# A change to a kernel

A Trainium2 kernel in raw Bass. Each change is traced through the code before it is run; then its result is given, and at the end why.

## The inputs

From the reference program:

~~~python
D_MODEL = 1024
BATCH = 1
SEQ = 512
DEPTH = 1
HEAD_DIM = 64
ATTN_WIDTH = D_MODEL // 2
N_ATTN_HEADS = ATTN_WIDTH // HEAD_DIM
N_KV_HEADS = 2
KV_WIDTH = N_KV_HEADS * HEAD_DIM
WINDOW = 128
BLOCK = 128
ROPE_THETA = 500000.0
ROTARY_DIM = HEAD_DIM // 4
POOL_WINDOWS = (2, 4, 8, 16)
N_POOL_GROUPS = len(POOL_WINDOWS)
POOL_WIDTH = D_MODEL // 2
POOL_GROUP_WIDTH = POOL_WIDTH // N_POOL_GROUPS
MIX_WIDTH = ATTN_WIDTH + POOL_WIDTH
IN_WIDTH = ATTN_WIDTH + 2 * KV_WIDTH + POOL_WIDTH
D_FF = 2816
EPS = 1e-6
DEPTH_2 = 2
CHUNK = 64
ROPE_THETA_2 = 10000.0
A_Q_HEADS = (D_MODEL // 2) // HEAD_DIM
A_KV_HEADS = A_Q_HEADS // 4
A_WINDOW = 128
A_PREV_CHUNKS = A_WINDOW // CHUNK
B_KEY_DIM = 128
B_VAL_DIM = 128
B_HEADS = (D_MODEL // 2) // B_VAL_DIM
B_BLOCK = 32
C_HEADS = D_MODEL // HEAD_DIM
C_PREV_CHUNKS = 8
REL_CLIP = 128
CONV_WIDTH = 3
A_Q_DIM = A_Q_HEADS * HEAD_DIM
A_KV_DIM = A_KV_HEADS * HEAD_DIM
B_QK_DIM = B_HEADS * B_KEY_DIM
B_V_DIM = B_HEADS * B_VAL_DIM
def setup_inputs(seed=0):
    out = dict(first_inputs(seed))
    for name, value in second_inputs(seed + 1).items():
        if name != "x":
            out[name + "_2"] = value
    return out
def setup_inputs(seed=0):
    import zlib
    import numpy as np
    out = dict(_drawn_inputs(seed))
    spreads = {}
    factors = {'sink_logits': 64.0, 'even_sinks_2': 64.0, 'hgrn_norm_w_2': 7.749, 'ffn_conv_b_2': 3.335}
    for name, (base, spread) in spreads.items():
        noise = np.random.default_rng([zlib.crc32(name.encode()), seed]).standard_normal(out[name].shape)
        drawn = base * np.exp(spread * noise) if base else spread * noise
        out[name] = jnp.asarray(drawn.astype(out[name].dtype))
    for name, factor in factors.items():
        out[name] = (out[name] * factor).astype(out[name].dtype)
    return out
~~~

## The kernel

This version passes the check below. Parts that the changes do not touch are left out, as marked.

~~~python
import concourse.bass as bass
import numpy as np
from concourse import mybir
from contextlib import ExitStack
# ... lines 5 to 10 stand in the diff
T = 512
D = 1024
KD = D // P
F = 2816
KF = F // P
NB = T // P
EPS = 1e-6
BIG = 1e30
HALF_TILES = (12, 10)
LAST_TILES = (8, 14)
HALF = T // 2
HALVED = ("down2", "out2", "down3", "out3", "down4")
HALF_TILE_COUNT = (1, KD, 1, KD, 1)
DOWNS, OUTS_HALVED = ("down2", "down3", "down4"), ("out2", "out3")
PAIR = 2 * KD * P
X_LOADS = 4
HGRN_BLOCK = 32
NHB = T // HGRN_BLOCK
POOL_WINDOWS = (2, 4, 8, 16)
PAD = 8
TAIL = 516
_VECS = [
    ("ffn1_norm", KD), ("mix_norm", KD), ("ffn2_norm", KD), ("final_norm", KD), ("norm_w_2", 8 * KD),
    ("ffn_conv_w_2", 2 * 3 * KF), ("ffn_conv_b_2", 2 * KF), ("pool_scale", 4), ("hgrn_norm_w_2", 4),
    ("hgrn_lb_logits_2", 8),
]
COL = {}
_c = 0
for _name, _n in _VECS:
    COL[_name] = _c
    _c += _n
NVEC = _c
class Stage:
    def __init__(self, name, kind, pairs, groups, evac, first=0, lead=0):
        self.name, self.kind, self.pairs, self.groups, self.evac = name, kind, pairs, groups, evac
        self.first, self.lead = first, lead
        self.woven = evac in ("stream", "split", "weave", "weave_add", "weave_hold")
# ... lines 48 to 61 left out
_q = _g = _p = 0
PAIR_TILES = []
for _s in STAGES:
    _s.q0, _s.g0, _s.p0 = _q, _g, _p
    _q += _s.pairs
    _g += _s.groups
    _p += sum(e % (2 * KD) > 0 for e in _s.tile_ends())
    PAIR_TILES += [2 * KD] * _s.pairs if _s.kind == "in" else list(HALF_TILES) * (KD - 1) + list(
        LAST_TILES if _s.name in DOWNS else HALF_TILES)
NPAIR = _q
BY = {s.name: s for s in STAGES}
for _n, _x, _r in (("up1", 0, 0), ("in1", 1, 1), ("up2", 2, 2), ("in2", 3, 4), ("up3", 4, 6), ("in3", 5, 8), ("up4", 6, 10)):
    BY[_n].x_index, BY[_n].stat = _x, _r
for _n, _x, _r, _v, _f in (("down1", 1, 1, "mix_norm", 0.5), ("out1", 2, 2, "ffn2_norm", 1.0), ("down2", None, 3, None, 0.5),
                           ("out2", None, 5, None, 1.0), ("down3", None, 7, None, 1.0), ("out3", None, 9, None, 1.0),
                           ("down4", None, 11, None, 1.0)):
    BY[_n].x_index, BY[_n].stat, BY[_n].next_norm, BY[_n].factor = _x, _r, (COL[_v] if _v else None), _f
NW = COL["norm_w_2"]
BARRIERS = {
    "down2": dict(kind="final", col=COL["final_norm"], next_col=NW + 0 * KD, x_index=3, stat=4, h0=0),
    "out2": dict(kind="post", col=NW + 1 * KD, next_col=NW + 2 * KD, x_index=4, stat=6, h0=8),
    "down3": dict(kind="post", col=NW + 3 * KD, next_col=NW + 4 * KD, x_index=5, stat=8, h0=16),
    "out3": dict(kind="post", col=NW + 5 * KD, next_col=NW + 6 * KD, x_index=6, stat=10, h0=24),
    "down4": dict(kind="post", col=NW + 7 * KD, next_col=None, x_index=None, stat=None, h0=32),
}
IN2_ORDER = [*range(10, 14), *range(18, 22), 14, 6, 15, 7, 16, 8, 17, 9, 4, 0, 1, 5, 2, 3]
IN1_ORDER = [6, 7, 8, 9, 4, 0, 1, 5, 2, 3]
IN3_ORDER = [t for c in range(KD) for t in (c, KD + c)]
IN3_STEPS = 12 * 2 * KD
WOVEN = (("in1", "out1"), ("in2", "out2"), ("in3", "out3"))
def pieces_at(first, second, step):
    pairs = first.pairs + second.pairs - int(second.name in HALVED)
    if step < 2 * KD or step >= 2 * KD * pairs or step % 4:
        return None
    return first.q0 + step // (2 * KD) + 1, step % (2 * KD) // 4
PIECED = [p[0] for a, b in WOVEN for g in range(2 * KD * (BY[a].pairs + BY[b].pairs))
# ... lines 98 to 104 stand in the diff
        eng.wait_ge(sem, count)
def chunk(t, m, width=T):
    if isinstance(m, int):
        return t[:, m * width:(m + 1) * width]
    return t[:, bass.ds(m * width, width)]
def column(t, c):
    return t[:, c:c + 1] if isinstance(c, int) else t[:, bass.ds(c, 1)]
def repeat(eng, n, body, first=0, last=0):
    first = min(first, n)
    last = min(last, n - first)
    for i in range(first):
        body(i)
    middle = n - first - last
    if middle == 1:
        body(first)
    elif middle > 1:
        with eng.Fori(first, n - last) as i:
            body(i)
    for i in range(n - last, n):
        body(i)
def build(nc, x_t, vecs, weights, mixer_consts, pool_tab, small_consts, pool_w, sinks, rel_bias, out_t, scratch, skew, stop=None):
    names = [s.name for s in STAGES]
    stages = STAGES if stop is None else STAGES[:names.index(stop) + 1]
    last_pair = stages[-1].q0 + stages[-1].pairs
    with ExitStack() as ctx:
        base = nc.sbuf_base
        place = [(base + 31) // 32 * 32]
        ROOM = T * 4
        def at(name, shape, dt, offset):
            return nc.alloc_sbuf_tensor_at(name, shape, dt, offset=offset)
        def new(name, words, dt=F32):
            t = at(name, [P, words], dt, place[0])
            place[0] += (words * 4 + 31) // 32 * 32
            return t
        def sem(name):
            return ctx.enter_context(nc.semaphore(name))
        act_at = place[0]
        act = new("act", 2 * KF * T, F32R)
        x_at = place[0]
        x_split = new("x_split", 2 * KD * T, F32R)
        h = new("h", KD * T)
# ... lines 146 to 156 stand in the diff
        vec = new("vec", NVEC)
# ... lines 158 to 163 stand in the diff
        proj = at("proj", [P, 24 * T], F32, act_at)
        mconst = at("mconst", [P, 3 * T], F32, act_at + 24 * ROOM)
        mix_hi = act[:, 28 * T:36 * T]
        mix_lo = act[:, 36 * T:44 * T]
        cos, sin = mconst[:, 0:T], mconst[:, T:2 * T]
        mask = mconst[:, 2 * T:2 * T + 384]
        perm = mconst[:, 2 * T + 384:3 * T]
        squares = at("squares", [P, KD * T], F32, act_at)
        open_hi = at("open_hi", [P, PAIR], F32R, act_at + 8 * ROOM)
        open_lo = at("open_lo", [P, PAIR], F32R, act_at + 12 * ROOM)
        y = at("y", [P, KD * T], F32, x_at)
        up_at = lambda n, words, k: at(n, [P, words], F32, act_at + k * ROOM)
        pool_at = act_at + 14 * ROOM
        pw = at("pw", [P, 4 * P], F32, pool_at)
        ptab = at("ptab", [P, 4 * TAIL], F32, pool_at + ROOM)
        csum = at("csum", [P, T + 1 + 2 * PAD], F32, pool_at + 6 * ROOM)
        pool_e = at("pool_e", [P, T + 1], F32, pool_at + 8 * ROOM)
        PLACE = [list(range(10)), [0, 1, 2, 3, 20, 21, 22, 23, 4, 16, 5, 17, 6, 18, 7, 19, 0, 8, 9, 1, 10, 11]]
        g_vtok = [up_at("g_vtok0", T, 10), up_at("g_vtok1", T, 2)]
        g_swap = [up_at("g_swap0", T, 11), up_at("g_swap1", T, 3)]
        EXPS_WIDTH = (T + 2, T)
        g_exps = [up_at("g_exps0", 4 * EXPS_WIDTH[0], 16), up_at("g_exps1", 4 * EXPS_WIDTH[1], 12)]
        g_turned = [[up_at("g_turned00", 2 * T, 12), up_at("g_turned01", 2 * T, 21)],
                    [up_at("g_turned10", 2 * T, 4), up_at("g_turned11", 2 * T, 6)]]
        hf, hv, hq, hg = (proj[:, k * T:(k + 4) * T] for k in (0, 4, 16, 20))
        hk, he, hc = up_at("hk", 4 * T, 4), up_at("he", 4 * T, 8), up_at("hc", 4 * T, 12)
        state = [up_at("state0", 4 * T, 28), up_at("state1", 4 * T, 36)]
        s_t, reset, o_norm, o_sq = sq, gated, gate, prod
        ring = up_at("ring", 6 * T, 0)
        v_tok = up_at("v_tok", 8 * T, 6)
        weigh = up_at("weigh", 4 * T, 14)
# ... lines 195 to 200 stand in the diff
        SCORE_BANK, TURN_BANK = 4, 6
        raw_landed = [sem(f"raw_landed{k}") for k in range(2)]
        x_landed = [sem(f"x_landed{k}") for k in range(X_LOADS + 1)]
        vec_landed = sem("vec_landed")
        small_landed = sem("small_landed")
        warm_clear = sem("warm_clear")
        first_landed = [sem(f"first_landed{j}") for j in range(X_LOADS)]
        first_hi = sem("first_hi")
        a_done, a_evac, a_sq, a_sum = sem("a_done"), sem("a_evac"), sem("a_sq"), sem("a_sum")
        a_ms, a_std, a_inv, a_spread = sem("a_ms"), sem("a_std"), sem("a_inv"), sem("a_spread")
        a_scaled, a_h, a_x_hi, a_x = sem("a_scaled"), sem("a_h"), sem("a_x_hi"), sem("a_x")
        last_hi, last_lo = sem("last_hi"), sem("last_lo")
        tile1_hi = sem("tile1_hi")
        opening_hi = sem("opening_hi")
        next_hi, next_lo = sem("next_hi"), sem("next_lo")
        tail_pool, tail_dve = sem("tail_pool"), sem("tail_dve")
        tail_pe, tail_act = sem("tail_pe"), sem("tail_act")
        first_lo = sem("first_lo")
        second_hi, second_lo = sem("second_hi"), sem("second_lo")
        hi_rounded = sem("hi_rounded")
        hi_piece = sem("hi_piece")
        lo_rounded = sem("lo_rounded")
        pair_done = sem("pair_done")
        evacuated = sem("evacuated")
        gate_ready = sem("gate_ready")
        gated_ready = sem("gated_ready")
        prod_ready = sem("prod_ready")
        prod_hi = sem("prod_hi")
        act_ready = sem("act_ready")
        u_ready = sem("u_ready")
        conv_a = sem("conv_a")
        conv_b = sem("conv_b")
        x_hi_ready = sem("x_hi_ready")
        x_ready = sem("x_ready")
        sq_ready = sem("sq_ready")
        ssum_ready = sem("ssum_ready")
        ms_ready = sem("ms_ready")
        std_ready = sem("std_ready")
        inv_ready = sem("inv_ready")
        spread = sem("spread")
        rstd_ready = sem("rstd_ready")
        h_ready = sem("h_ready")
        scaled_ready = sem("scaled_ready")
        mix_hi_ready = sem("mix_hi_ready")
        mix_ready = sem("mix_ready")
        out_landed = sem("out_landed")
        dve_step = sem("dve_step")
        pool_step = sem("pool_step")
        const_landed = sem("const_landed")
        tab_landed = sem("tab_landed")
        sink_landed = sem("sink_landed")
        far_ready = sem("far_ready")
        csum_done = sem("csum_done")
        csum_used = sem("csum_used")
        pool_diff = sem("pool_diff")
        pool_ps = sem("pool_ps")
        bias_landed = [sem(f"bias_landed{k}") for k in range(2)]
        part_done = sem("part_done")
        w_v_ps = sem("w_v_ps")
        w_v_done = sem("w_v_done")
        w_scores = sem("w_scores")
# ... lines 262 to 268 stand in the diff
        w_mix = sem("w_mix")
        g_rope_ps = sem("g_rope_ps")
        g_rope_read = sem("g_rope_read")
        rope_cos = sem("rope_cos")
        g_rope_done = sem("g_rope_done")
        g_swapped = sem("g_swapped")
        g_v_ps = sem("g_v_ps")
        g_v_done = sem("g_v_done")
        g_scores = sem("g_scores")
        g_max = sem("g_max")
        g_exped = sem("g_exped")
        g_normed = sem("g_normed")
        g_turned_ps = sem("g_turned_ps")
        g_copied = sem("g_copied")
        g_weighed = sem("g_weighed")
        bias_scaled = sem("bias_scaled")
        bias_ready = sem("bias_ready")
        table_landed = sem("table_landed")
        hg_sig = sem("hg_sig")
        hg_lb = sem("hg_lb")
        lb_ready = sem("lb_ready")
        hg_tb = sem("hg_tb")
        hg_f = sem("hg_f")
        hg_ln = sem("hg_ln")
        hg_cum = sem("hg_cum")
        hg_exp = sem("hg_exp")
        hg_diff = sem("hg_diff")
        hg_kend = sem("hg_kend")
        hg_q = sem("hg_q")
        hg_tp = sem("hg_tp")
        hg_ta = sem("hg_ta")
        hg_s_ps = sem("hg_s_ps")
        hg_s = sem("hg_s")
        hg_u_ps = sem("hg_u_ps")
        hg_state = sem("hg_state")
        hg_o = sem("hg_o")
# ... lines 305 to 318 left out
        def pool_gpsimd(eng):
            for g, w in enumerate(POOL_WINDOWS):
# ... lines 321 to 339 left out
                    eng.wait_ge(table_landed, 64)
                    eng.wait_ge(const_landed, 48)
                if hd >= 4:
                    eng.wait_ge(w_max, 8 * (hd // 2 - 1))
                eng.dma_start(own, skewed(hd)).then_inc(bias_landed[hd % 2], 16)
                eng.wait_ge(bias_landed[hd % 2], 16 * (hd // 2 + 1))
                eng.tensor_scalar(own, own, 8.0, None, ALU.mult).then_inc(bias_scaled, 1)
                eng.wait_ge(bias_scaled, hd + 1)
                eng.tensor_tensor(own[:, 3 * P:T], own[:, 3 * P:T], mask3[:, :], ALU.add).then_inc(bias_ready, 1)
        IN3, OUT3 = BY["in3"], BY["out3"]
        def split_block(st, g):
            if g <= st.first * KD:
                i, k = divmod(g - 1, st.first)
                return i, k, k == st.first - 1
            i, k = divmod(g - 1 - st.first * KD, KD - st.first)
            return KD + i, st.first + k, k == KD - st.first - 1
        def wait_tile(eng, st, i):
            ends = st.tile_ends()
            if ends[i] % (2 * KD) == 0:
                eng.wait_ge(pair_done, st.q0 + ends[i] // (2 * KD))
            else:
                eng.wait_ge(part_done, st.p0 + sum(e % (2 * KD) > 0 for e in ends[:i + 1]))
        PARTS = ((0, 1), (2,), (3,))
        NPARTS = len(PARTS)
        STEPS = KD * NPARTS
        def blocks_of(u):
            c, s = divmod(u, NPARTS)
            own, at_ = [], 0
            for n in PARTS[s]:
                own.append((n, at_, (n + 1) * P))
                at_ += (n + 1) * P
            return c, s, own, at_
        def rows_up_to(u):
            c, s = divmod(u, NPARTS)
            return 2 * (NB * c + PARTS[s][0])
        def pair_bank(c):
# ... lines 376 to 381 stand in the diff
            return slice(2 * (u % 4) + hh, 2 * (u % 4) + hh + n)
# ... lines 383 to 398 stand in the diff
                    pe.wait_ge(w_v_done, KD)
                if s == 0:
                    pe.wait_ge(evacuated, IN3.g0 + 2 * c + 2)
                if i >= 1:
                    pe.wait_ge(w_max, rows_up_to(i))
                ks = (2 * c + 1) % 6 * T
                for n, at_, w in own:
                    qs = 2 * c % 6 * T + n * P
                    for hh in range(2):
                        rows = slice(64 * hh, 64 * hh + 64)
# ... lines 409 to 415 stand in the diff
                if s == 0 and c >= 2:
                    pe.wait_ge(w_mix, c - 1)
                for n, at_, w in own:
                    for j in range(n + 1):
                        for hh in range(2):
                            vc = (c // 4 * NB + j) * T + c % 4 * P + 64 * hh
                            ins = pe.matmul(pair_bank(c)[64 * hh:64 * hh + 64, n * P:(n + 1) * P], v_tok[:, vc:vc + 64],
# ... lines 423 to 437 stand in the diff
            if 0 <= i < STEPS:
                c, s, own, _ = blocks_of(i)
                for part, (n, at_, w) in enumerate(own):
                    for hh in range(2):
                        eng.wait_ge(w_max, rows_up_to(i) + 2 * part + hh + 1)
                        eng.activation(weigh_at(i, hh)[:, at_:at_ + w], weigh_at(i, hh)[:, at_:at_ + w], ACT.Exp,
                                       bias=NEG[:, part_col(i, part, hh)], scale=-1.0,
                                       accum_out=ROW[:, part_col(i, part, hh)]).then_inc(w_probs, 1)
# ... lines 446 to 460 stand in the diff
                for part, (n, at_, w) in enumerate(own):
                    for hh in range(2):
                        if s == 0 and part == 0:
                            eng.wait_ge(bias_ready, 2 * c + hh + 1)
                        off = (NB - 1 - n) * P
                        bias = chunk(biases, c % 2 * 2 + hh)
# ... lines 467 to 473 stand in the diff
        GPARTS = (((0, 3), (1,), (2,)), ((0, 1), (2,), (3,)))
        GSTEPS = [4 * len(p) for p in GPARTS]
        def grouped_blocks(a, u):
            c, s = divmod(u, len(GPARTS[a]))
            own, at_, keys = [], 0, 0
            for n in GPARTS[a][s]:
                lo, hi = max(0, n - ATTENTIONS[a]["back"]), min(NB - 1, n + ATTENTIONS[a]["ahead"])
                own.append((n, lo, hi, at_, (hi - lo + 1) * P))
                at_ += (hi - lo + 1) * P + 1
                keys += hi - lo + 1
            return c, s, own, keys
        def grouped_rows(a, u):
            c, s = divmod(u, len(GPARTS[a]))
            return 2 * (4 * NB * a + NB * c + sum(len(p) for p in GPARTS[a][:s]))
        def grouped_col(u, part=0, hh=0, n=1):
            return slice(4 * (u % 4) + 2 * part + hh, 4 * (u % 4) + 2 * part + hh + n)
        INS, OUTS = (BY["in1"], BY["in2"]), (BY["out1"], BY["out2"])
        KEYS = [st.groups - 6 for st in INS]
        VALUES = [k + 3 for k in KEYS]
        ROPED = [[k, k + 1, k + 2, k + 4, k + 5] for k in KEYS]
        def tile_at(a, j):
            return chunk(proj, PLACE[a][j])
        def exps_at(a, u, hh):
            return chunk(g_exps[a], u % 2 * 2 + hh, EXPS_WIDTH[a])
        def g_turned_at(a, u):
            return g_turned[a][u % 2][:, :].rearrange("p (a t) -> p a t", a=2)
        def grouped_pe(pe, a, i):
            u0 = a * GSTEPS[0]
            u = i - 2
            if 0 <= u < GSTEPS[a]:
                c, s, own, _ = grouped_blocks(a, u)
                pe.wait_ge(g_normed, u0 + u + 1)
                if u >= 1:
                    pe.wait_ge(g_copied, u0 + u)
                for hh in range(2):
                    to = 0
                    for n, lo, hi, at_, w in own:
                        for j in range(hi - lo + 1):
                            ins = pe.transpose(bank(TURN_BANK + hh)[:, to:to + P], exps_at(a, u, hh)[:, at_ + j * P:at_ + (j + 1) * P], ident)
                            to += P
                ins.then_inc(g_turned_ps, 1)
            if 0 <= i < GSTEPS[a]:
                c, s, own, _ = grouped_blocks(a, i)
# ... lines 517 to 521 left out
                to = 0
                for n, lo, hi, at_, w in own:
                    for hh in range(2):
                        rows = slice(64 * hh, 64 * hh + 64)
                        keys = tile_at(a, KEYS[a]) if hh == c // 2 else g_swap[a]
                        ins = pe.matmul(bank(SCORE_BANK + hh)[:, to:to + w], tile_at(a, ROPED[a][1 + c])[rows, n * P:(n + 1) * P],
                                        keys[rows, lo * P:(hi + 1) * P], start=True, stop=True)
                    to += w
                ins.then_inc(g_scores, 1)
            u = i - 3
            if 0 <= u < GSTEPS[a]:
                c, s, own, _ = grouped_blocks(a, u)
# ... lines 534 to 538 left out
                to = 0
                for n, lo, hi, at_, w in own:
                    for j in range(hi - lo + 1):
                        vc = (lo + j) * P + 64 * (c // 2)
                        for hh in range(2):
                            ins = pe.matmul(pair_bank(c)[64 * hh:64 * hh + 64, n * P:(n + 1) * P], g_vtok[a][:, vc:vc + 64],
                                            g_turned_at(a, u)[:, hh, to:to + P], start=j == 0, stop=j == hi - lo)
                        to += P
                ins.then_inc(g_weighed, 1)
        def mixed_at(a, i):
            c, s = divmod(i - len(GPARTS[a]) - 3, len(GPARTS[a]))
            return c if s == 0 and 0 <= c < 4 else None
        def grouped_act(eng, a, i):
            u0 = a * GSTEPS[0]
            u = i - 2
            if 0 <= u < GSTEPS[a]:
# ... lines 555 to 558 left out
                both = bank(TURN_BANK, 2).rearrange("p (a t) -> p a t", a=2)
                eng.activation(g_turned_at(a, u)[:, :, 0:w], both[:, :, 0:w], ACT.Copy).then_inc(g_copied, 1)
            c = mixed_at(a, i)
            if c is not None:
                eng.wait_ge(g_weighed, u0 + len(GPARTS[a]) * (c + 1))
                eng.activation(chunk(mix_hi, c), pair_bank(c), ACT.Copy).then_inc(mix_hi_ready, 1)
            if 0 <= i < GSTEPS[a]:
                c, s, own, _ = grouped_blocks(a, i)
                for part, (n, lo, hi, at_, w) in enumerate(own):
                    for hh in range(2):
                        eng.wait_ge(g_max, grouped_rows(a, i) + 2 * part + hh + 1)
                        p = exps_at(a, i, hh)[:, at_:at_ + w + 1]
                        eng.activation(p, p, ACT.Exp, bias=NEG[:, grouped_col(i, part, hh)], scale=-1.0,
                                       accum_out=ROW[:, grouped_col(i, part, hh)]).then_inc(g_exped, 1)
        def grouped_dve(eng, a, i, link):
            u0 = a * GSTEPS[0]
            u = i - 1
            if 0 <= u < GSTEPS[a]:
                c, s, own, _ = grouped_blocks(a, u)
# ... lines 578 to 580 left out
                for part, (n, lo, hi, at_, w) in enumerate(own):
                    for hh in range(2):
                        p = exps_at(a, u, hh)[:, at_:at_ + w]
                        ins = eng.tensor_scalar(p, p, INV[:, grouped_col(u, part, hh)], None, ALU.mult)
                ins.then_inc(g_normed, 1)
            if 0 <= i < GSTEPS[a]:
                c, s, own, _ = grouped_blocks(a, i)
                eng.wait_ge(g_scores, u0 + i + 1)
                to = 0
                for part, (n, lo, hi, at_, w) in enumerate(own):
                    for hh in range(2):
                        k = 8 * a + 2 * c + hh
                        eng.tensor_copy(exps_at(a, i, hh)[:, at_ + w:at_ + w + 1], neg_sink[:, k:k + 1])
                        eng.tensor_tensor_reduce(out=exps_at(a, i, hh)[:, at_:at_ + w], in0=bank(SCORE_BANK + hh)[:, to:to + w],
                                                 in1=key_bias(n, lo, hi - lo + 1), scale=-0.125, scalar=neg_sink[:, k:k + 1],
                                                 op0=ALU.add, op1=ALU.min, accum_out=NEG[:, grouped_col(i, part, hh)]).then_inc(g_max, 1)
                    to += w
# ... lines 598 to 628 left out
        def hgrn_pe(pe, g):
            hd, e = divmod(g - 64, 2 * KD)
            if 0 <= hd < 4 and e == 6:
# ... lines 632 to 634 left out
                for n in range(NB):
                    ins = pe.transpose(bank(O_BANK)[:, n * P:(n + 1) * P], chunk(hf, hd)[:, n * P:(n + 1) * P], ident)
                ins.then_inc(hg_tp, 1)
            if 0 <= hd < 4 and e == 12:
# ... lines 639 to 642 left out
                for n in range(NB):
                    ins = pe.transpose(bank(O_BANK)[:, n * P:(n + 1) * P], chunk(hv, hd)[:, n * P:(n + 1) * P], ident)
                ins.then_inc(hg_tp, 1)
            if 0 <= hd < 4 and e == 14:
# ... lines 647 to 649 left out
                for b in range(NHB - 1):
                    n, r = divmod(b, 4)
# ... lines 652 to 655 left out
            hd, e = divmod(g - 80, 2 * KD)
# ... lines 657 to 681 left out
            if 0 <= hd < 4 and e == 13:
                pe.wait_ge(hg_on, hd + 1)
                for n in range(NB):
                    ins = pe.transpose(bank(S_BANK)[:, n * P:(n + 1) * P], o_norm[:, n * P:(n + 1) * P], ident)
                ins.then_inc(hg_turned, 1)
        def hgrn_act(eng, g):
# ... lines 688 to 707 left out
            hd, e = divmod(g - 64, 2 * KD)
            if 0 <= hd < 4 and e == 7:
                eng.wait_ge(hg_tp, 2 * hd + 1)
                eng.activation(chunk(hf, hd), bank(O_BANK), ACT.Copy).then_inc(hg_tb, 1)
            if 0 <= hd < 4 and e == 13:
                eng.wait_ge(hg_tp, 2 * hd + 2)
                eng.activation(chunk(hv, hd), bank(O_BANK), ACT.Copy).then_inc(hg_ta, 1)
            hd, e = divmod(g - 80, 2 * KD)
# ... lines 716 to 725 left out
            if 0 <= hd < 4 and e == 15:
                eng.wait_ge(hg_gated, hd + 1)
                eng.activation(chunk(mix_hi, 4 + hd), chunk(hg, hd), ACT.Copy).then_inc(mix_hi_ready, 1)
# ... lines 729 to 738 left out
        def hgrn_dve(eng, g, link):
# ... lines 740 to 773 left out
            for hd in range(4):
                at_ = 64 + 2 * KD * hd
                if g in (at_ + 15, at_ + 17):
                    if g == at_ + 15:
# ... lines 778 to 780 left out
                    for b in range(8) if g == at_ + 15 else range(8, NHB - 1):
                        n, r = divmod(b, 4)
                        add = bank(UPDATE_BANKS[r])[:, n * P:(n + 1) * P]
                        to = state[hd % 2][:, state_col(b + 1)]
                        if b == 0:
                            eng.tensor_copy(to, add).then_inc(hg_state, 1)
                        else:
                            eng.wait_ge(hg_state, (NHB - 1) * hd + b)
                            eng.scalar_tensor_tensor(to, state[hd % 2][:, state_col(b)], decay[:, NHB * hd + b:NHB * hd + b + 1], add,
                                                     ALU.mult, ALU.add).then_inc(hg_state, 1)
            hd, e = divmod(g - 80, 2 * KD)
# ... lines 792 to 815 left out
            hd, e = divmod(g - 104, 2 * KD)
# ... lines 817 to 856 left out
        def last_part(t, q, part):
            n = LAST_TILES[1] * P // 2
            return t[:, q % 2 * PAIR + part * n:q % 2 * PAIR + (part + 1) * n]
# ... lines 860 to 865 left out
        def _(sp):
# ... lines 867 to 919 left out
        def _(pe):
            def keep_warm(n, own):
                for _ in range(n):
# ... lines 923 to 931 left out
            def spread_roots(r):
                pe.wait_ge(inv_ready, r + 1)
                for n in range(NB):
                    ins = pe.transpose(bank(STATS_BANK)[:, n * P:(n + 1) * P], inv4[:, n:n + 1].to_broadcast([P, P]), ident)
# ... lines 936 to 960 left out
            def spread_half(hf, st):
# ... lines 962 to 965 left out
                for n in range(NB // 2):
                    b = NB // 2 * hf + n
                    ins = pe.transpose(inv_half(st, hf)[:, n * P:(n + 1) * P], inv4[:, b:b + 1].to_broadcast([P, P]), ident)
                ins.then_inc(a_spread if hf == 0 else spread, 1)
            def last_tile_pe(st):
# ... lines 971 to 993 left out
                if st.name == "down4":
                    for m in (1, 3):
                        pe.matmul(tail_bank(st, m)[:, cols(1)], ident, half_chunk(h, m, 1), start=True, stop=False)
                    mean_half(1, st)
                    for m in (5, 7):
                        pe.matmul(tail_bank(st, m)[:, cols(1)], ident, half_chunk(h, m, 1), start=True, stop=False)
                    spread_half(1, st)
                    for m in (1, 3, 5, 7):
                        pe.wait_ge(scaled_ready, BARRIERS[st.name]["h0"] - 8 + m + 1)
                        pe.matmul(tail_bank(st, m)[:, cols(1)], ident, tail_product(m, 1)[:, cols(1)], start=False, stop=True)\
# ... lines 1004 to 1077 left out
            def value_product(st, pair, kk, n):
                q, k, first = st.q0 + pair, 4 * (pair % 2) + kk, 2 * ((st.g0 + 1) % 2)
                b = ((6, 7, 2 - first, 3 - first), (first, first + 1, 5, 6))[pair // 2][n]
                at_ = q % 2 * PAIR + kk * T
                return product(b, chunk(x_split, k)[:, n * P:(n + 1) * P], chunk(x_split, KD + k)[:, n * P:(n + 1) * P],
                               w_hi[:, at_:at_ + T], w_lo[:, at_:at_ + T], k == 0, k == KD - 1)
            def values_pe(st):
# ... lines 1085 to 1103 left out
                for pair in range(1, 4):
                    order = [(kk, n) for kk in range(4) for n in range(NB)]
                    if pair == 2:
                        order = [(kk, n) for kk, n in order if n < NB - 1] + [(kk, NB - 1) for kk in range(4)]
                    for at_, (kk, n) in enumerate(order):
                        g = 2 * KD * pair + at_ + 1
                        if pair == 1:
# ... lines 1111 to 1115 left out
                        elif kk == 0 and n == 0:
                            pe.wait_ge(lo_rounded, q + pair + 1)
                        if pair == 2 and kk == 0 and n == NB - 1:
                            pe.wait_ge(w_v_done, 1)
                        last = value_product(st, pair, kk, n)
                        if pair % 2 and kk == 3:
# ... lines 1122 to 1129 left out
                    if pair == 2:
# ... lines 1131 to 1141 left out
            def stream_pe(pe, st):
                values_pe(st)
                for g in range(st.lead + 1, IN3_STEPS + 1):
                    j, k = divmod(g - st.lead - 1, KD)
# ... lines 1146 to 1157 left out
                    if g in SLOTS:
                        slot_pe(pe, SLOTS[g])
            def split_pe(pe, st):
                for g in range(1, KD * KD // 2 + 1):
# ... lines 1162 to 1175 left out
                    if IN3_STEPS + g in SLOTS:
                        slot_pe(pe, SLOTS[IN3_STEPS + g])
                second_pass_pe(st, w_mix, 0, lambda k: k)
            def weave_pe(pe, st, a):
                end = KD * st.groups
                own = {2: TURN_BANK, 3: TURN_BANK + 1, 4: 3} if a else {}
# ... lines 1182 to 1184 left out
                for g in range(2 * KD + 1 if a else 1, end + 1):
                    j, k = divmod(g - 1, KD)
# ... lines 1187 to 1214 left out
                    if g == end - 14:
                        pe.wait_ge(evacuated, st.g0 + VALUES[a] + 1)
                        for n in range(NB):
                            ins = pe.transpose(pair_bank(0)[:, n * P:(n + 1) * P], tile_at(a, VALUES[a])[:, n * P:(n + 1) * P], ident)
# ... lines 1219 to 1244 left out
            for st in stages:
# ... lines 1246 to 1255 left out
                elif st.kind == "in":
# ... lines 1257 to 1260 left out
                    halves = st.name in ("up3", "up4")
                    def body(i, u=2, st=st, r_hi=r_hi, r_lo=r_lo, ready=ready, mixed=mixed, stats_at=stats_at, halves=halves):
                        for s in range(u):
                            slot = (st.q0 + s) % 2
                            opens = isinstance(i, int) and i == 0 and s == 0 and not mixed
                            if opens and halves:
                                first_pair_pe(st)
                                continue
                            follows = halves and isinstance(i, int) and i == 0 and s == 1
# ... lines 1270 to 1332 left out
        def round_weights(eng, q, i, per):
# ... lines 1334 to 1338 left out
            eng.activation(w_hi[:, w], raw[:, w], ACT.Copy).then_inc(hi_rounded, 1)
        def round_piece(eng, piece):
            if piece:
# ... lines 1342 to 1346 left out
                eng.activation(w_hi[:, w], raw[:, w], ACT.Copy).then_inc(hi_piece, 1)
# ... lines 1348 to 1377 left out
        def round_x(eng, n, m, col):
            eng.activation(chunk(x_split, m), chunk(h, m), ACT.Copy, scale=column(vec, col + m)).then_inc(x_hi_ready, 1)
# ... lines 1380 to 1384 left out
        def _(eng):
# ... lines 1386 to 1408 left out
            def round_x_half(st, bar, m, hf):
# ... lines 1410 to 1414 left out
                eng.activation(half_chunk(x_split, m, hf), half_chunk(h, m, hf), ACT.Copy, scale=column(vec, bar["next_col"] + m))\
                    .then_inc(x_hi_ready if hf else a_x_hi, 1)
            def break_out_act(st, bar):
                q = st.q0 + st.pairs
                for m in range(KD):
                    if m < 3:
                        round_piece(eng, (q - 1, m + 1))
                    elif m < 7:
                        if m == 3:
                            eng.wait_ge(raw_landed[q % 2], 16 * (q // 2 + 1))
                        eng.activation(open_piece(open_hi, m - 3), k_piece(raw, q, m - 3), ACT.Copy)\
# ... lines 1426 to 1433 left out
            def next_weights_piece(st, q, p):
# ... lines 1435 to 1437 left out
                eng.activation(next_piece(w_hi, st, q + 1, p), next_piece(raw, st, q + 1, p), ACT.Copy)\
# ... lines 1439 to 1485 left out
            def break_act(st, bar):
# ... lines 1487 to 1489 left out
                for part in range(2):
                    eng.activation(last_part(w_hi, q - 1, part), last_part(raw, q - 1, part), ACT.Copy)\
                        .then_inc(hi_rounded if part else last_hi, 1)
# ... lines 1493 to 1495 left out
                if not ends:
                    eng.wait_ge(raw_landed[q % 2], 16 * (q // 2 + 1))
                    eng.activation(tile_half(w_hi, q, 1), tile_half(raw, q, 1), ACT.Copy).then_inc(tile1_hi, 1)
                square_half(st, 0)
                root_half(st, 0)
                if ends:
                    square_half(st, 1)
                    root_half(st, 1)
                    for m in (1, 3, 5, 7):
                        eng.wait_ge(tail_pe, m // 2 + 1)
                        eng.activation(half_chunk(h, m, 1), tail_bank(st, m)[:, cols(1)], ACT.Copy).then_inc(tail_act, 1)
                    return
                eng.wait_ge(pair_done, q - 1)
                eng.activation(tile_half(w_hi, q, 0), tile_half(raw, q, 0), ACT.Copy).then_inc(hi_rounded, 1)
# ... lines 1510 to 1513 left out
            eng.activation(tiny[:, 250:251], vec[:, 0:1], ACT.Copy)
            for j in range(X_LOADS):
                last = j == X_LOADS - 1
                eng.wait_ge(raw_landed[0] if last else first_landed[j], 16)
                eng.activation(first_piece(w_hi, j), first_piece(raw, j), ACT.Copy).then_inc(hi_rounded if last else first_hi, 1)
# ... lines 1519 to 1522 left out
            for p in range(4):
                eng.activation(k_piece(w_hi, 1, p), k_piece(raw, 1, p), ACT.Copy).then_inc(hi_rounded if p == 3 else second_hi, 1)
            for m in range(KD):
                square_apart(eng, 0, m)
            for st in stages:
                if st.name in IN:
                    a = IN.index(st.name)
                    end = KD * st.groups
                    for g in range(1, end + 1):
                        if g == (7, 26)[a]:
                            root(st.stat)
                        if a == 0 and g in (25, 33, 41, 49):
                            p = (g - 25) // KD
                            eng.wait_ge(pool_ps, p + 1)
                            eng.activation(chunk(mix_hi, 4 + p), bank(4 + p), ACT.Copy, scale=column(vec, COL["pool_scale"] + p))\
# ... lines 1538 to 1545 left out
                        if g == end - 14:
                            eng.wait_ge(g_v_ps, a + 1)
                            eng.activation(g_vtok[a][:, :], pair_bank(0), ACT.Copy).then_inc(g_v_done, 1)
# ... lines 1549 to 1551 left out
                if st.name in OUT:
                    a = OUT.index(st.name)
                    for g in range(1, KD * KD // (2 if a else 1) + 1):
# ... lines 1555 to 1558 left out
                        i, _, end = split_block(st, g)
# ... lines 1560 to 1567 left out
                if st.name == "in3":
                    for g in range(1, IN3_STEPS + 1):
                        if g in SLOTS:
                            slot_act(eng, SLOTS[g])
# ... lines 1572 to 1577 left out
                        if 41 <= g <= 44 or 61 <= g <= 64:
# ... lines 1579 to 1586 left out
                            eng.activation(chunk(v_tok, NB * fh + n), bank(b), ACT.Copy, scale=inv4[:, n:n + 1]).then_inc(w_v_done, 1)
                    continue
                if st.name == "out3":
                    for g in range(1, KD * KD // 2 + 1):
                        if IN3_STEPS + g in SLOTS:
                            slot_act(eng, SLOTS[IN3_STEPS + g])
# ... lines 1593 to 1613 left out
                def pair_step(i, s, per, st=st, f0=f0):
# ... lines 1615 to 1620 left out
                    if st.evac in ("add", "hold"):
# ... lines 1622 to 1625 left out
                        for k, m in enumerate(ms):
# ... lines 1627 to 1634 left out
                    if st.evac in ("silu", "conv"):
                        wait_act(eng, prod_ready, f0 + 1 + f)
                        eng.activation(chunk(act, f), prod[:, :], ACT.Copy).then_inc(prod_hi, 1)
# ... lines 1638 to 1656 left out
        def _(eng):
# ... lines 1658 to 1666 left out
            def evacuate_half(st, hf):
# ... lines 1668 to 1673 left out
                if st.evac == "add":
                    to = half_chunk(h, KD - 1, hf)
                    ins = eng.scalar_tensor_tensor(to, own, st.factor, to, ALU.mult, ALU.add)
# ... lines 1677 to 1679 left out
            def evacuate_out_half(st, hf, m):
# ... lines 1681 to 1684 left out
                to = half_chunk(y, m, hf)
                eng.tensor_tensor(to, bank(second_bank(st, m))[:, cols(hf)], to, ALU.add).then_inc(evacuated if hf else a_evac, 1)
# ... lines 1687 to 1829 left out
            def break_dve(st, bar):
# ... lines 1831 to 1836 left out
                if st.evac == "add":
                    to = chunk(h, KD - 2)
                    eng.scalar_tensor_tensor(to, own, st.factor, to, ALU.mult, ALU.add).then_inc(evacuated, 1)
# ... lines 1840 to 1900 left out
            for st in stages:
                if st.name in IN:
# ... lines 1903 to 1906 left out
                    for g in range(1, end + 1):
# ... lines 1908 to 1924 left out
                        if g % KD == 0 and (a == 0 or g >= 4 * KD):
                            for j in (0, 1, 2, 3) if a and g == 4 * KD else (g // KD - 1,):
                                wait_tile(eng, st, j)
                                b = {2: TURN_BANK, 3: TURN_BANK + 1, 4: 3}.get(j if a else 0, 2 * ((st.g0 + j) % 2))
# ... lines 1929 to 1950 left out
                if st.name in OUT:
                    a = OUT.index(st.name)
                    link(eng.memset(ssum[:, :], 0.0))
                    for g in range(1, KD * KD // (2 if a else 1) + 1):
                        grouped_dve(eng, a, slot_at(a, KD * INS[a].groups + g), link)
                        i, _, end = split_block(st, g)
# ... lines 1957 to 1981 left out
                if st.name == "in3":
                    for g in range(1, IN3_STEPS + 1):
                        if g % (2 * KD) == 13:
                            rest_piece(eng, pieces_at(IN3, OUT3, g - 1))
                        if g in SLOTS:
                            slot_dve(eng, SLOTS[g], link)
# ... lines 1988 to 2003 left out
                if st.name == "out3":
                    link(eng.memset(ssum[:, :], 0.0))
                    for g in range(1, KD * KD // 2 + 1):
                        if IN3_STEPS + g in SLOTS:
                            slot_dve(eng, SLOTS[IN3_STEPS + g], link)
                        i, _, end = split_block(st, g)
# ... lines 2010 to 2039 left out
                def pair_step(i, s, per, st=st, f0=f0, conv0=conv0, layer=layer):
# ... lines 2041 to 2069 left out
                    elif st.evac == "project":
                        wait(eng, pair_done, done)
                        out = chunk(proj, f, 2 * T).rearrange("p (a t) -> p a t", a=2)
                        both = bank(b, 2).rearrange("p (a t) -> p a t", a=2)
                        eng.tensor_tensor(out, both, rstd[:, None, :].to_broadcast([P, 2, T]), ALU.mult)\
                            .then_inc(evacuated, 1)
                    elif st.kind == "in" or s % 2:
                        wait_act(eng, pair_done, done)
                        ms = [2 * s + 4 * i, 2 * s + 1 + 4 * i] if st.kind == "in" else [s // 2 + 2 * i]
                        for k, m in enumerate(ms):
# ... lines 2080 to 2084 left out
                        for k, m in enumerate(ms):
# ... lines 2086 to 2113 left out
        def _(eng):
# ... lines 2115 to 2159 left out
def lay_out(inputs):
# ... lines 2161 to 2163 left out
    vecs = np.concatenate([feat(a[n].reshape(-1)) for n, _ in _VECS], axis=1)
# ... lines 2165 to 2169 left out
    def split(t, first, order):
        t = t.reshape(-1, P, KD, P)[:, :, order].reshape(-1, P, D)
        both = [t[:, :, :first * P], t[:, :, first * P:]]
        cols = [b.transpose(1, 0, 2).reshape(P, -1) for b in both]
# ... lines 2174 to 2197 left out
def shape_constants():
# ... lines 2199 to 2230 left out
    for g, w in enumerate(POOL_WINDOWS):
# ... lines 2232 to 2253 left out
~~~

## The check

Each version is built for the chip and then run in the instruction-level simulator with its race detector on. The run must end, and the outputs must be finite and agree with the reference within bounds. A version can fail by a data race, a semaphore race, a deadlock, NaN or inf, wrong values, a read of memory that it has not written, or a refusal by the build. The simulator fills memory that was never written with NaN and refuses most reads of bytes that still belong to an earlier tile.

## Change 1, to the kernel above

~~~diff
--- before.py
+++ after.py
@@ -5,6 +5,7 @@
 F32 = mybir.dt.float32
 F32R = mybir.dt.float32r
 U32 = mybir.dt.uint32
+U16 = mybir.dt.uint16
 ALU = mybir.AluOpType
 ACT = mybir.ActivationFunctionType
 P = 128
@@ -98,7 +99,7 @@
           for p in [pieces_at(BY[a], BY[b], g)] if p and p[1] == 0]
 def whole_rounds(q):
     return q + 1 - sum(p <= q for p in PIECED)
-SLOTS = {84 + 16 * i // 3 if i < 21 else 196 + 28 * (i - 21) // 6: i for i in range(28)}
+SLOTS = {84 + 16 * i // 3 if i < 21 else 196 + 4 * (i - 21): i for i in range(29)}
 ATTENTIONS = [dict(back=1, ahead=1), dict(back=1, ahead=0)]
 def wait(eng, sem, count):
     if not isinstance(count, int) or count > 0:
@@ -146,11 +147,13 @@
         raw = new("raw", 2 * PAIR)
         w_hi = new("w_hi", 2 * PAIR, F32R)
         w_lo = new("w_lo", 2 * PAIR, F32R)
+        halves_at = place[0]
         gate = new("gate", T)
         gated = new("gated", T)
         up = new("up", T)
         prod = new("prod", T)
         shifted = new("shifted", T + 2)
+        sq_at = place[0]
         sq = new("sq", 2 * T)
         ssum = new("ssum", T)
         rstd = new("rstd", T)
@@ -158,6 +161,8 @@
         small = new("small", 3 * P)
         lbs = new("lbs", 32)
         tiny = new("tiny", 256)
+        spare_at = place[0]
+        new("spare", T)
         arena_words = (place[0] - base + 3) // 4
         ctx.enter_context(nc.sbuf_tensor("arena", [P, arena_words], F32))
         ident, mean_d, mean_head = small[:, 0:P], small[:, P:2 * P], small[:, 2 * P:3 * P]
@@ -195,6 +200,11 @@
         turned = up_at("turned", 4 * T, 18)
         biases = up_at("biases", 4 * T, 22)
         mask3 = up_at("mask3", P, 26)
+        weigh_words = at("weigh_words", [P, 8 * T], U16, act_at + 14 * ROOM)
+        turned_words = at("turned_words", [P, 8 * T], U16, act_at + 18 * ROOM)
+        halves = at("halves", [P, 8 * T], U16, halves_at)
+        crossed = [[at(f"crossed{k}{hh}", [P, 2 * T], U16, o) for hh, o in enumerate(pair)]
+                   for k, pair in enumerate(((sq_at, sq_at + ROOM), (act_at + 27 * ROOM, spare_at)))]
         ps = ctx.enter_context(nc.psum_tensor("ps", [P, 8 * T], F32))
         bank = lambda b, n=1: ps[:, b * T:(b + n) * T]
         STATS_BANK, WARM_BANK = 4, 7
@@ -262,7 +272,8 @@
         w_max = sem("w_max")
         w_probs = sem("w_probs")
         w_normed = sem("w_normed")
-        w_turned = sem("w_turned")
+        w_halved = sem("w_halved")
+        w_crossed = [sem(f"w_crossed{k}") for k in range(2)]
         w_copied = sem("w_copied")
         w_weighed = sem("w_weighed")
         w_mix_hi = sem("w_mix_hi")
@@ -376,6 +387,8 @@
             return bank(1 + c % 2 * 2)
         def weigh_at(u, hh):
             return chunk(weigh, u % 2 * 2 + hh)
+        def halves_at_slot(u, hh):
+            return halves[:, (u % 2 * 2 + hh) * 2 * T:(u % 2 * 2 + hh + 1) * 2 * T]
         def turned_at(u):
             return turned[:, u % 2 * 2 * T:(u % 2 + 1) * 2 * T].rearrange("p (a t) -> p a t", a=2)
         def row_col(u, hh=0, n=1):
@@ -383,16 +396,6 @@
         def part_col(u, part=0, hh=0, n=1):
             return slice(4 * (u % 4) + 2 * part + hh, 4 * (u % 4) + 2 * part + hh + n)
         def slot_pe(pe, i):
-            u = i - 2
-            if 0 <= u < STEPS:
-                w = blocks_of(u)[3]
-                pe.wait_ge(w_normed, u + 1)
-                if u >= 1:
-                    pe.wait_ge(w_copied, u)
-                for hh in range(2):
-                    for j in range(w // P):
-                        ins = pe.transpose(bank(TURN_BANK + hh)[:, j * P:(j + 1) * P], weigh_at(u, hh)[:, j * P:(j + 1) * P], ident)
-                ins.then_inc(w_turned, 1)
             if 0 <= i < STEPS:
                 c, s, own, _ = blocks_of(i)
                 if i == 0:
@@ -409,7 +412,7 @@
                         ins = pe.matmul(bank(SCORE_BANK + hh)[:, at_:at_ + w], ring[rows, qs:qs + P], ring[rows, ks:ks + w],
                                         start=True, stop=True)
                 ins.then_inc(w_scores, 1)
-            u = i - 3
+            u = i - 4
             if 0 <= u < STEPS:
                 c, s, own, _ = blocks_of(u)
                 pe.wait_ge(w_copied, u + 1)
@@ -423,15 +426,27 @@
                                             turned_at(u)[:, hh, at_ + j * P:at_ + (j + 1) * P], start=j == 0, stop=j == n)
                 ins.then_inc(w_weighed, 1)
         def slot_act(eng, i):
-            u = i - 2
+            u = i - 3
             if 0 <= u < STEPS:
                 w = blocks_of(u)[3]
-                eng.wait_ge(w_turned, u + 1)
+                eng.wait_ge(w_crossed[u % 2], 32 * (u // 2 + 1))
                 if u >= 2:
                     eng.wait_ge(w_weighed, u - 1)
-                both = bank(TURN_BANK, 2).rearrange("p (a t) -> p a t", a=2)
-                eng.activation(turned_at(u)[:, :, 0:w], both[:, :, 0:w], ACT.Copy).then_inc(w_copied, 1)
-            c, s = divmod(i - 6, NPARTS)
+                for hh in range(2):
+                    to = turned_words[:, (u % 2 * 2 + hh) * 2 * T:(u % 2 * 2 + hh) * 2 * T + 2 * w]
+                    ins = eng.activation(to.rearrange("p (w s) -> p w s", s=2),
+                                         crossed[u % 2][hh][:, 0:2 * w].rearrange("p (s w) -> p w s", s=2), ACT.Copy)
+                ins.then_inc(w_copied, 1)
+            u = i - 1
+            if 0 <= u < STEPS:
+                w = blocks_of(u)[3]
+                eng.wait_ge(w_halved, u + 1)
+                if u >= 2:
+                    eng.wait_ge(w_copied, u - 1)
+                for hh in range(2):
+                    eng.dma_start_transpose(crossed[u % 2][hh][:, 0:2 * w].rearrange("p (b q) -> p b q", q=P),
+                                            halves_at_slot(u, hh)[:, 0:2 * w]).then_inc(w_crossed[u % 2], 16)
+            c, s = divmod(i - 7, NPARTS)
             if s == 0 and 0 <= c < KD:
                 eng.wait_ge(w_weighed, NPARTS * (c + 1))
                 eng.activation(chunk(mix_hi, c), pair_bank(c), ACT.Copy).then_inc(w_mix_hi, 1)
@@ -446,15 +461,21 @@
         def slot_dve(eng, i, link):
             u = i - 1
             if 0 <= u < STEPS:
-                c, s, own, _ = blocks_of(u)
+                c, s, own, w = blocks_of(u)
                 rows = 2 * len(own)
                 eng.wait_ge(w_probs, rows_up_to(u) + rows)
                 link(eng.reciprocal(INV[:, part_col(u, n=rows)], ROW[:, part_col(u, n=rows)]))
-                for part, (n, at_, w) in enumerate(own):
+                for part, (n, at_, n_keys) in enumerate(own):
                     for hh in range(2):
-                        p = weigh_at(u, hh)[:, at_:at_ + w]
+                        p = weigh_at(u, hh)[:, at_:at_ + n_keys]
                         ins = eng.tensor_scalar(p, p, INV[:, part_col(u, part, hh)], None, ALU.mult)
                 ins.then_inc(w_normed, 1)
+                eng.wait_ge(w_normed, u + 1)
+                if u >= 2:
+                    eng.wait_ge(w_crossed[u % 2], 32 * (u // 2))
+                words = weigh_words[:, u % 2 * 4 * T:(u % 2 + 1) * 4 * T].rearrange("p (a w s) -> p a s w", a=2, s=2)[:, :, :, 0:w]
+                to = halves[:, u % 2 * 4 * T:(u % 2 + 1) * 4 * T].rearrange("p (a n) -> p a n", a=2)[:, :, 0:2 * w]
+                eng.tensor_copy(to.rearrange("p a (s w) -> p a s w", s=2), words).then_inc(w_halved, 1)
             if 0 <= i < STEPS:
                 c, s, own, _ = blocks_of(i)
                 eng.wait_ge(w_scores, i + 1)
@@ -467,7 +488,7 @@
                         eng.tensor_tensor_reduce(out=weigh_at(i, hh)[:, at_:at_ + w], in0=bank(SCORE_BANK + hh)[:, at_:at_ + w],
                                                  in1=bias[:, off:off + w], scale=-0.125, scalar=3e38, op0=ALU.add, op1=ALU.min,
                                                  accum_out=NEG[:, part_col(i, part, hh)]).then_inc(w_max, 1)
-            c, s = divmod(i - 6, NPARTS)
+            c, s = divmod(i - 7, NPARTS)
             if s == 0 and 0 <= c < KD:
                 eng.wait_ge(w_mix_hi, c + 1)
                 eng.tensor_tensor(chunk(mix_lo, c), pair_bank(c), chunk(mix_hi, c).bitcast(F32), ALU.subtract).then_inc(w_mix, 1)
~~~

### Trace

1. The hunks in order.
 - U16 alias is added.
 - SLOTS grows from 28 to 29 entries, and the tail becomes `196 + 4 * (i - 21)`.
 - `halves_at`, `sq_at`, `spare_at` and a new T-word `spare` are added.
 - The views `weigh_words`, `turned_words`, `halves`, `crossed` are added.
 - `w_turned` goes; `w_halved` and `w_crossed[0..1]` arrive.
 - `halves_at_slot` is added.
 - `slot_pe` loses its transposes (banks 6 and 7), and the weighing moves from i-3 to i-4.
 - `slot_act` merges at i-3, issues two DMA transposes at i-1, and mixes at i-7.
 - `slot_dve` adds a wait on `w_normed` and a U16 copy into `halves`, and mixes at i-7.

2. SLOTS. i=20 gives 84+106=190. i=21..28 give 196, 200, 204, 208, 212, 216, 220, 224. The keys are distinct, and 224 = 192+32 is the last step of out3's loop. STEPS is 8*3=24. The last weighing, u=23, falls at i=27. The last mix, c=7, falls at 7+21=28. All 29 slots are needed and all exist.

3. Space, in words:
 - act 22528, x_split 8192, h 4096, raw/w_hi/w_lo 12288: 47104.
 - gate, gated, up, prod 2048; shifted 514 padded to 520; sq 1024; ssum and rstd 1024: 51720.
 - vec: 32+64+132+44+4+4+8 = 288; small 384; lbs 32; tiny 256: 52680.
 - spare 512: 53192 words = 212768 bytes.

 The Trainium skill, on SBUF, gives about 208 KiB usable after the descriptor scratch, which is 212992. That leaves 224 bytes for `nc.sbuf_base`, whose value is not printed. It fits for a small base; this stays a residual risk.

4. View extents. `halves` is 8*512*2 = 8192 bytes, exactly gate, gated, up and prod (4*2048, with no padding between them). `crossed[k][hh]` is 2*512*2 = 2048 bytes = ROOM. Pair 0 fills the two rooms of `sq`. Pair 1 takes room 27 and `spare`. `mask3` occupies only P words of room 26, and mix_hi starts at 28, so room 27 is free of the named layer tiles. `weigh_words` covers rooms 14-17 and `turned_words` 18-21, the same bytes as `weigh` and `turned`.

5. Is the layout right? For u=0, w=384. The DVE source is viewed `(a w s) -> a s w`, a=2, T words each, cut to 384. The destination per hh is [s=0: 384 low halves][s=1: 384 high halves], 768 U16. The DMA source is `halves[:, 0:768]` of the slot at (u%2*2+hh)*1024, the same place. The output is 6 blocks of 128, so `crossed[p, b*128+q]` holds source row q, column b*128+p. The ACT reads `(s w) -> w s` and writes word j*128+q, half s. The result is turned[key p, j*128+q] = weigh[q, j*128+p], as the removed PE transpose gave. For the last, u=23, w=512 and 2w=1024 fills the room exactly. Widths are 384, 384, 512.

6. Are the values preserved? Even where U16 is converted through fp32, as in the ACT `activation`, every integer below 65536 is exact, and U16 output restores it. The copies lie wholly in SBUF, so the narrow PSUM write rule does not apply. The DVE operands have partition plus three free dimensions. No integer bit pattern is interpreted as a NaN.

7. DMA transpose legality. The Trainium skill's DMA page asks for an HWDGE issuer, a 2-byte dtype, an SBUF destination, partitions a multiple of 16 and 32-byte alignment. The ACT queue issues it, U16 is 2 bytes, 128 partitions, and the starts are 32-byte multiples. The same page warns of two transposing streams corrupting one another; both of these are issued from ACT, and the printed code has no other DMA transpose. Both transposes being in flight at once is one stream.

8. Can `w_crossed[k]` be met by the wrong increments? Each u adds 16+16. The ACT wait for u is 32*(u//2+1): u=0 gives 32, u=2 gives 64, u=22 gives 384. Transposes u+2 issue in slot u+3, where the first block has already waited for u's full count. So only the two DMAs of u feed that wait, and the full total is required. DVE's wait for u=2 is 32, also a full total, reached before DMA 2 can issue because that needs `w_halved` 3. No ambiguous wait.

9. Buffer reuse.
 - `halves`, u=2 over u=0: DVE waits `w_crossed[0]` >= 32, so both reads have ended.
 - `crossed`, DMA u over u-2: ACT waits `w_copied` >= u-1, which slot i=u+1 produced a few lines earlier for i-3=u-2.
 - `turned`, u over u-2: `w_weighed` >= u-1, increment from PE slot u+2; ACT needs it in slot u+3.
 - `weigh`, step i over i-2: the removed transposes used to precede `w_scores`. The reader is now the DVE copy in slot i-1. ACT waits its `w_halved` before the exponentials of i-1, and DVE waits their `w_probs` in slot i before the overwrite. Ordered by semaphores, not only by queue.
 - Normalise then copy on DVE: `eng.wait_ge(w_normed, u + 1)` closes the read after write.

10. Deadlock. Slot i: ACT needs `w_halved` = i from DVE slot i; DVE's first half needs `w_probs` of step i-1 from ACT slot i-1. DVE's crossed wait concerns a DMA issued in ACT slot i-2. PE slot i needs `w_copied` = i-3, from ACT slot i-1. ACT already waited on DVE's `w_max` in the same slot for i<24, so the new wait adds no cycle there with `rest_piece`. At i=24, g=208, 208%16=0, not 13, so `rest_piece` is not in front.

11. Pair banks. The mix of c waits `w_weighed` 3(c+1), reached in PE slot 3c+6; mix slot is 3c+7. PE for c+2 starts in slot 3c+10 and waits `w_mix` c+1. Ordered.

12. Borrowed bytes. First `halves` write is in slot 1, g=89, after the layer's earlier norm work; the first crossed DMA follows `w_halved`, behind scores from PE. The split loop covers 32 of 64 products, so completed tiles and their squares belong to the second pass, behind `w_mix`. By then ACT has received every DMA. The interior evacuation lines of in3 and out3 are left out, so use of gate..prod or `sq` there cannot be excluded on the page. `spare` is written by DMA before any read.

13. Weighing: no fault follows from the printed lines. The riskiest new access is the DMA write into the borrowed `crossed` rooms, closed by the ACT `w_copied` wait and the full 32-per-step count. The remaining exposure is the 224-byte space margin and the hidden evacuations. The forecast is that the version passes.

Verdict before the run: it passes the check (chance of passing: 70 in 100).

### Result

The version read memory that it had not written, or went out of bounds.

~~~text
RuntimeError: Attempt to read data for sbuf tensor weigh_words_99 (id: 57) accessed memory that's potentially conflicting with
  - weigh_95 (line 135, 
~~~

## Trying a fix

The message names the refused read, `weigh_words_99` (id 57), and a conflicting tensor, `weigh_95`. Its line 135 is the `alloc_sbuf_tensor_at` call inside `at`; the rest is cut. Both tensors start at `act_at + 14 * ROOM` and cover rooms 14 to 17. In each step `slot_dve` writes scores through `weigh_at`, ACT exponentiates and DVE normalises them there; `tensor_copy` into `halves` then reads those bytes through the change's separate tensor `weigh_words`. The semaphores order this read, but the bytes still belong to `weigh`. The repair must supply a U16 view of the tensor that wrote them, hence `bitcast` at the definition. `turned_words` has the mirrored slip: ACT writes it and PE reads `turned`. `halves` and `crossed` are each written and read under one tensor.

~~~diff
--- before.py
+++ after.py
@@ -201,6 +201,6 @@
         biases = up_at("biases", 4 * T, 22)
         mask3 = up_at("mask3", P, 26)
-        weigh_words = at("weigh_words", [P, 8 * T], U16, act_at + 14 * ROOM)
-        turned_words = at("turned_words", [P, 8 * T], U16, act_at + 18 * ROOM)
+        weigh_words = weigh[:, :].bitcast(U16)
+        turned_words = turned[:, :].bitcast(U16)
         halves = at("halves", [P, 8 * T], U16, halves_at)
         crossed = [[at(f"crossed{k}{hh}", [P, 2 * T], U16, o) for hh, o in enumerate(pair)]
~~~

Each pair of names becomes one tensor, so the halving copy reads bytes that `weigh` owns and the weighing reads bytes that `turned` owns. A view of 4 * T words gives 8 * T U16 elements, so every later slice keeps its place; no space or count changes. The new risk is a `bitcast` between dtypes of different size, which no printed line uses. The DMA transposes and the left-out uses of `sq` and `gate` to `prod` may hide a second fault. Chance of passing: 66 in 100.

The patched version passed the check.

The check passes, so both views build and the DMA transposes give right values. The two views were not tested apart, so the one of `turned` is not proven necessary. The addresses, instructions and waits stay as before: the patch satisfies the ownership rule and quiets the check while the program does the same. It gives up no part of the change. The patched version was not run on a chip.

## Why change 1 failed

The check's own text decides the case: it refuses most reads of bytes that still belong to an earlier tile. Equal addresses and full ordering do not lift that. Before the change, the removed PE transposes read the probabilities through `weigh_at`, and ACT wrote the turned values through `turned_at`, so writer and reader shared one tensor.

By the code a chip would read the intended words in either version; only the checker objects.

The trace in hindsight. Step 4's "the same bytes as `weigh` and `turned`" is true, but the trace took equal bytes as sufficient and never asked under which name they had been written. Step 5 followed values through the alias, and step 9 followed its ordering, with the same assumption. Step 12 asked about first writes only for `halves`, crossed and `spare`. Step 13's "no fault follows from the printed lines" is therefore false, and its list of remaining exposure leaves out the alias.

The evidence was printed: `at` calls `nc.alloc_sbuf_tensor_at` with a new name, the scores, exponentials and normalised values are all written through `weigh_at`, and the check states its rule on ownership. The mix line reinterprets with `chunk(mix_hi, c).bitcast(F32)`, not with a second allocation.

Step 10 gives a weak reason in one place. It tests g=208 against `g % (2 * KD) == 13`, which is printed in the in3 loop, running only to 192. Slot 24 falls in out3's loop at its own g=16. There no `rest_piece` is printed in front of `slot_dve`, so its conclusion agrees with the printed lines, but parts of that loop are left out.

The 224-byte margin recounts correctly; the patched version keeps `spare` and builds. The evacuations that steps 12 and 13 left open brought no second failure in that run.

To carry over. When a change adds a second `alloc_sbuf_tensor_at` name over live bytes, for another dtype or any other reason, check for each read that the bytes were written under that same name; for most reads matching addresses and correct semaphores do not satisfy this checker, while a bitcast of the original tensor does.
